# Reordered first-sequence norm/transpose pipeline and re-paced weight conversion at kernel start

A Trainium2 kernel in raw Bass for eight cores, reviewed for correctness before it was run.

## The reference

~~~python
import jax, jax.numpy as jnp
from jax import lax
import numpy as np
D_MODEL = 2048
BATCH = 16
SEQ = 2048
DEPTH = 1
HEAD_DIM = 128
ATTN_PATTERNS = ((128, 1), (512, 4), (2048, 16))
N_GROUPS = len(ATTN_PATTERNS)
HEADS_PER_GROUP = 4
ATTN_QKV = N_GROUPS * HEADS_PER_GROUP * HEAD_DIM
ATTN_OUT = HEADS_PER_GROUP * HEAD_DIM
BLK = 128
CONV_WIDTH = 1024
CONV_K = 3
MEM_LEN = 256
MEM_HEADS = 4
MEM_HEAD_DIM = 256
MEM_W = MEM_HEADS * MEM_HEAD_DIM
N_BRANCH = 3
EPS = 1e-6
SPLIT_SIZES = (ATTN_QKV, ATTN_QKV, ATTN_QKV, ATTN_OUT,
               CONV_WIDTH, CONV_WIDTH, CONV_WIDTH, CONV_WIDTH,
               MEM_W, MEM_W, N_BRANCH * D_MODEL)
IN_COLS = int(sum(SPLIT_SIZES))
SPLIT_IDX = [int(i) for i in np.cumsum(SPLIT_SIZES)[:-1]]
kernel_name = "hybrid_dilated_attn_shortconv_memory_gated_merge"
def rms_norm(t, g):
    tf = t.astype(jnp.float32)
    y = tf * lax.rsqrt(jnp.mean(tf * tf, axis=-1, keepdims=True) + EPS) * g.astype(jnp.float32)
    return y.astype(t.dtype)
def banded_causal_attn(q, k, v, span):
    N, L, H, E = q.shape
    nb = -(-L // BLK)
    pad = nb * BLK - L
    q = jnp.pad(q, ((0, 0), (0, pad), (0, 0), (0, 0)))
    k = jnp.pad(k, ((0, 0), (BLK, pad), (0, 0), (0, 0)))
    v = jnp.pad(v, ((0, 0), (BLK, pad), (0, 0), (0, 0)))
    qb = q.reshape(N, nb, BLK, H, E)
    def two_blocks(t):
        t = t.reshape(N, nb + 1, BLK, H, E)
        return jnp.concatenate([t[:, :-1], t[:, 1:]], axis=2)
    kb, vb = two_blocks(k), two_blocks(v)
    s = jnp.einsum('nbqhe,nbkhe->nbhqk', qb.astype(jnp.float32), kb.astype(jnp.float32)) * (E ** -0.5)
    qpos = jnp.arange(BLK)[:, None] + BLK
    kpos = jnp.arange(2 * BLK)[None, :]
    rel = qpos - kpos
    band = (rel >= 0) & (rel <= span)
    valid = (jnp.arange(nb)[:, None] * BLK + kpos - BLK) >= 0
    mask = band[None] & valid[:, None, :]
    s = jnp.where(mask[None, :, None], s, -jnp.inf)
    m = jnp.max(s, axis=-1, keepdims=True)
    p = jnp.exp(s - m)
    den = jnp.sum(p, axis=-1, keepdims=True)
    o = jnp.einsum('nbhqk,nbkhe->nbqhe', p / den, vb.astype(jnp.float32))
    lse = (m + jnp.log(den))[..., 0]
    o = o.reshape(N, nb * BLK, H, E)[:, :L]
    lse = lse.transpose(0, 1, 3, 2).reshape(N, nb * BLK, H)[:, :L]
    return o, lse
def dilated_causal_attn(q, k, v, window, dilation):
    B, S, H, E = q.shape
    L = S // dilation
    def to_classes(t):
        return t.reshape(B, L, dilation, H, E).transpose(0, 2, 1, 3, 4).reshape(B * dilation, L, H, E)
    o, lse = banded_causal_attn(to_classes(q), to_classes(k), to_classes(v), window // dilation)
    o = o.reshape(B, dilation, L, H, E).transpose(0, 2, 1, 3, 4).reshape(B, S, H, E)
    lse = lse.reshape(B, dilation, L, H).transpose(0, 2, 1, 3).reshape(B, S, H)
    return o, lse
def setup_inputs(seed: int = 0) -> dict:
    key = jax.random.key(seed)
    ks = jax.random.split(key, 16)
    f32 = jnp.float32
    def w(k, shape, fan_in):
        return jax.random.normal(k, shape, f32) * (fan_in ** -0.5)
    def gain(k, shape):
        return 1.0 + 0.02 * jax.random.normal(k, shape, f32)
    return {
        "x": jax.random.normal(ks[0], (BATCH, SEQ, D_MODEL), f32),
        "mem": jax.random.normal(ks[1], (BATCH, MEM_LEN, D_MODEL), f32),
        "norm_g": gain(ks[2], (D_MODEL,)),
        "mem_norm_g": gain(ks[3], (D_MODEL,)),
        "w_in": w(ks[4], (D_MODEL, IN_COLS), D_MODEL),
        "attn_q_norm": gain(ks[5], (N_GROUPS, HEAD_DIM)),
        "attn_k_norm": gain(ks[6], (N_GROUPS, HEAD_DIM)),
        "conv_w": w(ks[7], (CONV_K, CONV_WIDTH), CONV_K),
        "mem_w_kv": w(ks[8], (D_MODEL, 2 * MEM_W), D_MODEL),
        "mem_q_norm": gain(ks[9], (MEM_HEAD_DIM,)),
        "mem_k_norm": gain(ks[10], (MEM_HEAD_DIM,)),
        "w_br_attn": w(ks[11], (ATTN_OUT, D_MODEL), ATTN_OUT),
        "w_br_conv": w(ks[12], (CONV_WIDTH, D_MODEL), CONV_WIDTH),
        "w_br_mem": w(ks[13], (MEM_W, D_MODEL), MEM_W),
        "w_out": w(ks[14], (D_MODEL, D_MODEL), D_MODEL),
    }
def reference(x, mem, norm_g, mem_norm_g, w_in, attn_q_norm, attn_k_norm, conv_w,
              mem_w_kv, mem_q_norm, mem_k_norm, w_br_attn, w_br_conv, w_br_mem, w_out):
    B, S, D = x.shape
    for _layer in range(DEPTH):
        h = rms_norm(x, norm_g)
        proj = jnp.einsum('bsd,dc->bsc', h, w_in)
        (q, k, v, z_attn, conv_b, conv_c, conv_v, z_conv,
         mem_q, z_mem, gates) = jnp.split(proj, SPLIT_IDX, axis=-1)
        q = q.reshape(B, S, N_GROUPS, HEADS_PER_GROUP, HEAD_DIM)
        k = k.reshape(B, S, N_GROUPS, HEADS_PER_GROUP, HEAD_DIM)
        v = v.reshape(B, S, N_GROUPS, HEADS_PER_GROUP, HEAD_DIM)
        outs, lses = [], []
        for g, (window, dilation) in enumerate(ATTN_PATTERNS):
            qg = rms_norm(q[:, :, g], attn_q_norm[g])
            kg = rms_norm(k[:, :, g], attn_k_norm[g])
            o, lse = dilated_causal_attn(qg, kg, v[:, :, g], window, dilation)
            outs.append(o)
            lses.append(lse)
        alpha = jax.nn.softmax(jnp.stack(lses, axis=0), axis=0)
        a = jnp.sum(alpha[..., None] * jnp.stack(outs, axis=0), axis=0)
        a = a.reshape(B, S, ATTN_OUT).astype(x.dtype) * jax.nn.silu(z_attn)
        u = conv_c * conv_v
        y = sum(conv_w[j] * jnp.pad(u, ((0, 0), (j, 0), (0, 0)))[:, :S] for j in range(CONV_K))
        c = conv_b * y * jax.nn.silu(z_conv)
        mh = rms_norm(mem, mem_norm_g)
        mkv = jnp.einsum('bmd,dc->bmc', mh, mem_w_kv)
        mk, mv = jnp.split(mkv, 2, axis=-1)
        M = mem.shape[1]
        mq = rms_norm(mem_q.reshape(B, S, MEM_HEADS, MEM_HEAD_DIM), mem_q_norm)
        mk = rms_norm(mk.reshape(B, M, MEM_HEADS, MEM_HEAD_DIM), mem_k_norm)
        mv = mv.reshape(B, M, MEM_HEADS, MEM_HEAD_DIM)
        ms = jnp.einsum('bshe,bmhe->bhsm', mq.astype(jnp.float32), mk.astype(jnp.float32)) * (MEM_HEAD_DIM ** -0.5)
        mp = jax.nn.softmax(ms, axis=-1)
        mo = jnp.einsum('bhsm,bmhe->bshe', mp, mv.astype(jnp.float32))
        mo = mo.reshape(B, S, MEM_W).astype(x.dtype) * jax.nn.silu(z_mem)
        gt = jax.nn.sigmoid(gates.astype(jnp.float32).reshape(B, S, N_BRANCH, D)).astype(x.dtype)
        merged = (gt[:, :, 0] * jnp.einsum('bsc,cd->bsd', a, w_br_attn)
                  + gt[:, :, 1] * jnp.einsum('bsc,cd->bsd', c, w_br_conv)
                  + gt[:, :, 2] * jnp.einsum('bsc,cd->bsd', mo, w_br_mem))
        x = x + jnp.einsum('bsd,de->bse', merged, w_out)
    return x
~~~

## The kernel before

This version passed the check below.

Parts that the change does not touch are left out, as marked.

~~~python
import contextlib
import numpy as np
import ml_dtypes
import concourse.bass as bass
import concourse.mybir as mybir
from concourse.bass_utils import run_bass_kernel_spmd
F32 = mybir.dt.float32
BF16 = mybir.dt.bfloat16
AF = mybir.ActivationFunctionType
ALU = mybir.AluOpType
S = 2048
D = 2048
NKC = 16
INC = 17408
EPS = 1e-6
NW = 6
DEPTH = NW - 1
C_Q, C_K, C_V, C_ZA = 0, 1536, 3072, 4608
C_CB, C_CC, C_CV, C_CZ = 5120, 6144, 7168, 8192
C_MQ, C_MZ, C_G = 9216, 10240, 11264
DIL = (1, 4, 16)
class _Op:
# ... lines 23 to 35 left out
class Prog:
    ENGS = ("pe", "act", "dve", "pool", "sp")
# ... lines 38 to 40 left out
    def op(self, eng, fn, reads=(), writes=()):
# ... lines 42 to 44 left out
        o.eng, o.fn, o.reads, o.writes, o.is_dma = eng, fn, _parts(reads), _parts(writes), False
        o.token = None
        o.pre = None
        self.ops.append(o)
    def dma(self, eng, fn, chan, reads=(), writes=()):
# ... lines 50 to 55 left out
        R = len(chan.sems)
        o.token = (chan.sems[n % R], 16 * (n // R + 1))
        o.pre = (chan.sems[n % R], 16 * (n // R)) if n >= R else None
        self.ops.append(o)
    def analyze(self, eng_sems, epoch=4096):
# ... lines 61 to 108 left out
    def emit(self, eng_name, eng):
        waited = {}
        for o in self.ops:
            if o.eng != eng_name:
                continue
            toks = [self.ops[d].token for d in o.deps]
            if o.pre is not None:
                toks.append(o.pre)
            for sem, val in toks:
# ... lines 118 to 126 left out
def build(nseq=2, debug=False):
    nc = bass.Bass("TRN2", target_bir_lowering=False)
    def din(name, shape, dt=F32):
        return nc.dram_tensor(name, list(shape), dt, kind="ExternalInput").ap()
# ... lines 131 to 149 left out
    y = nc.dram_tensor("y", [nseq, S, D], F32, kind="ExternalOutput").ap()
    dbg = None
    if debug:
        dbg = nc.dram_tensor("dbg", [128, 36 * 2048], BF16, kind="ExternalOutput").ap()
    def dscr(name, nblk, nk):
        return nc.dram_tensor(name, [nblk, 128, nk, 128], BF16, kind="Internal").ap()
    ws = {
# ... lines 157 to 161 left out
        "out": nc.dram_tensor("ws_out", [16, 128, 4, 512], BF16, kind="Internal").ap(),
    }
    mts = nc.dram_tensor("mts", [4, 128, 16, 512], BF16, kind="Internal").ap()
# ... lines 165 to 174 left out
    with es:
        def sb(name, shape, dt):
            return es.enter_context(nc.sbuf_tensor(name, list(shape), dt))
        hT = sb("hT", [128, 16, 2048], BF16)
        bo = sb("bo", [128, 20, 2048], BF16)
        Db = sb("Db", [128, 4, 2048], BF16)
        wp = sb("wp", [128, NW, 2048], BF16)
        tmp = sb("tmp", [128, 7, 512], F32)
        ub = sb("ub", [128, 2, 514], F32)
# ... lines 184 to 189 left out
        gq = sb("gq", [128, 3], F32)
        gk = sb("gk", [128, 3], F32)
        gmq = sb("gmq", [128, 2], F32)
        gmk = sb("gmk", [128, 2], F32)
        cw = sb("cw", [128, 3, 8], F32)
        sml = sb("sml", [128, 16], F32)
        psb = [es.enter_context(nc.psum_tensor("ps%d" % i, [128, 512], F32)) for i in range(8)]
        def sem(name):
            return es.enter_context(nc.semaphore(name))
        eng_sems = {e: [sem("s_%s_%d" % (e, i)) for i in range(6)] for e in ("pe", "act", "dve", "pool")}
        eng_sems["sp"] = []
        ch_w = _Chan([sem("c_w%d" % i) for i in range(NW)])
        ch_cv = _Chan([sem("c_cv%d" % i) for i in range(8)])
        ch_x = _Chan([sem("c_x%d" % i) for i in range(4)])
        ch_st = _Chan([sem("c_st%d" % i) for i in range(4)])
        ch_n = _Chan([sem("c_n%d" % i) for i in range(4)])
        ch_m = _Chan([sem("c_m%d" % i) for i in range(4)])
        ch_c = _Chan([sem("c_c%d" % i) for i in range(4)])
        def emit_all(P, plan):
            ps_idle = list(range(8))
            def ps_alloc():
                assert ps_idle, "all psum banks live"
                return ps_idle.pop(0)
            def ps_free(i):
                assert i not in ps_idle
                ps_idle.append(i)
            def PSB(i):
                return ("ps", i)
            def T(i):
                return tmp[:, i, :]
            def TB(i):
                return tmp[:, i, :].bitcast(BF16)
            def TK(i):
                return ("tmp", i)
            def BO(j, c=None):
                return ("bo", j) if c is None else ("bo", j, c)
            def mm(out, lhsT, rhs, start, stop, reads, writes):
                P.op("pe", lambda e: e.matmul(out, lhsT, rhs, start=start, stop=stop, skip_group_check=True),
                     reads, writes)
            def act(out, in_, func, reads, writes, scale=None, bias=None, accum_out=None):
                kw = {}
                if scale is not None:
                    kw["scale"] = scale
                if bias is not None:
                    kw["bias"] = bias
                if accum_out is not None:
                    kw["accum_out"] = accum_out
                P.op("act", lambda e: e.activation(out=out, in_=in_, func=func, **kw), reads, writes)
            def tt(eng, out, in0, in1, op, reads, writes):
                P.op(eng, lambda e: e.tensor_tensor(out=out, in0=in0, in1=in1, op=op), reads, writes)
            def stt(out, in0, scalar, in1, op0, op1, reads, writes):
                P.op("dve", lambda e: e.scalar_tensor_tensor(out=out, in0=in0, scalar=scalar, in1=in1,
                                                             op0=op0, op1=op1), reads, writes)
            def ts(eng, out, in0, scalar1, op0, reads, writes):
                P.op(eng, lambda e: e.tensor_scalar(out=out, in0=in0, scalar1=scalar1, scalar2=None, op0=op0),
                     reads, writes)
            def cp(eng, out, in_, reads, writes):
                if eng == "act":
                    P.op("act", lambda e: e.activation(out=out, in_=in_, func=AF.Copy), reads, writes)
                else:
                    P.op(eng, lambda e: e.tensor_copy(out=out, in_=in_), reads, writes)
            wst = {"req": [], "issued": 0, "consumed": 0, "conv": 0, "cap": NW, "gate": []}
            CONV_AHEAD = 32
            def w_convert_upto(n):
                paced = wst["cap"] + 3 * max(0, wst["consumed"] - NW) // 2
                while wst["conv"] < min(len(plan), n, paced):
                    for (name, j) in plan[wst["conv"]]:
                        convert(name, j, wst["gate"])
                    wst["conv"] += 1
            def w_issue(n):
                desc = plan[n]
                slot = n % NW
                off = 0
                for (name, j) in desc:
                    nk = wnk[name]
                    dst = wp[:, slot, off * 128:(off + nk) * 128]
                    src = ws[name][j].rearrange("p k c -> p (k c)")
                    P.dma("sp", lambda e, dst=dst, src=src: e.dma_start(out=dst, in_=src), ch_w,
                          reads=[("ws", name, j)], writes=[("w", slot)])
                    off += nk
            def w_prefetch(limit):
                w_convert_upto(limit + CONV_AHEAD - NW)
                while wst["issued"] < min(len(plan), limit):
                    w_issue(wst["issued"])
                    wst["issued"] += 1
            def wget_group(descs, hold=0):
                descs = [tuple(d) for d in descs]
                if P.dry:
                    wst["req"].extend(descs)
                    return [(None, None)] * len(descs)
                n0 = wst["consumed"]
                assert len(descs) <= NW
                for i, d in enumerate(descs):
                    assert plan[n0 + i] == d, (n0 + i, plan[n0 + i], d)
                w_convert_upto(n0 + CONV_AHEAD)
                while wst["issued"] < min(len(plan), n0 + NW - hold):
                    w_issue(wst["issued"])
                    wst["issued"] += 1
                wst["consumed"] += len(descs)
                out = []
                for i in range(len(descs)):
                    slot = (n0 + i) % NW
                    out.append((wp[:, slot, :].rearrange("p (k c) -> p k c", c=128), ("w", slot)))
                return out
            def wget(*desc):
                return wget_group([desc])[0]
            conv_done = set()
            def convert(name, j, gate):
                if (name, j) in conv_done:
                    return
                conv_done.add((name, j))
                dst = ws[name][j]
                src = wsrc[name][j // 4, j % 4] if name == "out" else wsrc[name][j]
                P.dma("pool", lambda e: e.dma_start(out=dst, in_=src), ch_cv, reads=gate, writes=[("ws", name, j)])
            def cdma(dst, src, key):
                P.dma("sp", lambda e: e.dma_start(out=dst, in_=src, allow_slow_non_contiguous=True), ch_c, writes=[key])
            def constants():
                with nc.allow_non_contiguous_dma(reason="tiny const loads"):
                    cdma(gq[:], attn_q_norm.rearrange("g e -> e g"), "gq")
                    cdma(gk[:], attn_k_norm.rearrange("g e -> e g"), "gk")
                    cdma(m01[:], c_m01, "m01")
                    cdma(m2[:], c_m2, "m2")
                    cdma(m0[:], c_m0, "m0")
                    cdma(cw[:], conv_w.rearrange("j (c p) -> p j c", p=128), "cw")
                    cdma(gmq[:], mem_q_norm.rearrange("(e p) -> p e", p=128), "gmq")
                    cdma(gmk[:], mem_k_norm.rearrange("(e p) -> p e", p=128), "gmk")
            if not P.dry:
                cdma(ident[:], c_ident, "ident")
                P.op("dve", lambda e: e.memset(ones[:], 1.0), writes=["ones"])
            def norm_transpose(tiles, xslots, eng, first):
                nx = len(xslots)
                xs = [bo[:, k:k + 2, :].rearrange("p a b -> p (a b)").bitcast(F32) for k in xslots]
                xk = [[BO(k), BO(k + 1)] for k in xslots]
                if first:
                    gb, gbk = bo[:, 8:10, :].rearrange("p a b -> p (a b)").bitcast(F32), [BO(8), BO(9)]
                else:
                    gb, gbk = tmp[:, 0:4, :].rearrange("p a b -> p (a b)"), [TK(k) for k in range(4)]
                hb = [Db[:, 0, :], Db[:, 1, :]]
                hbk = [[("mT", k) for k in range(4)], [("mT", k) for k in range(4, 8)]]
                nt = len(tiles)
                chan = ch_n if eng == "pool" else ch_x
                def load(i):
                    src = tiles[i][0]
                    P.dma(eng, lambda e, s3=i % nx, src=src: e.dma_start(out=xs[s3], in_=src), chan, writes=xk[i % nx])
                def gain(i):
                    gvec = tiles[i][1]
                    if i == 0 or tiles[i - 1][1] is not gvec:
                        P.dma(eng, lambda e: e.dma_start(out=gb, in_=gvec.partition_broadcast(128)), chan, writes=gbk)
                def stats(i):
                    s3, s = i % nx, i % 2
                    ssq = sml[:, s:s + 1]
                    lnv = sml[:, 2 + s:3 + s]
                    rstd = sml[:, 4 + s:5 + s]
                    act(hb[s], xs[s3], AF.Square, xk[s3], hbk[s] + [("ssq", s)], accum_out=ssq)
                    act(lnv, ssq, AF.Ln, [("ssq", s)], [("lnv", s)], scale=1.0 / D, bias=EPS)
                    act(rstd, lnv, AF.Exp, [("lnv", s)], [("rstd", s)], scale=-0.5)
                def scaled(i):
                    s3, s = i % nx, i % 2
                    rstd = sml[:, 4 + s:5 + s]
                    stt(hb[s], xs[s3], rstd, gb, ALU.mult, ALU.mult, xk[s3] + gbk + [("rstd", s)], hbk[s])
                def turned(i):
                    s = i % 2
                    dstT, col, dst_keys = tiles[i][2:5]
                    for half in range(2):
                        b_ = ps_alloc()
                        pv = psb[b_][:].bitcast(BF16)
                        for q in range(8):
                            kc = half * 8 + q
                            o_ = pv[:, q * 128:(q + 1) * 128]
                            i_ = hb[s][:, kc * 128:(kc + 1) * 128]
                            P.op("pe", lambda e, o_=o_, i_=i_: e.transpose(o_, i_, ident[:]),
                                 hbk[s] + ["ident"], [PSB(b_)])
                        dst = dstT[:, half * 8:(half + 1) * 8, col:col + 128]
                        srcp = pv.rearrange("p (q t) -> p q t", t=128)
                        cp("act" if half == 0 else "dve", dst, srcp, [], [PSB(b_)] + dst_keys[half])
                        ps_free(b_)
                gain(0)
                for i in range(min(nx, nt)):
                    load(i)
                yield
                for i in range(nt + 1):
                    if i >= 1:
                        turned(i - 1)
                    if first:
                        yield
                    if i < nt:
                        if i:
                            gain(i)
                        stats(i)
                        scaled(i)
                        if i + nx < nt:
                            load(i + nx)
                    yield
            def HT(*cs):
                return [("hT", half, c) for half in range(2) for c in cs]
            def proj_fm(wv, wk, c):
                b_ = ps_alloc()
                for kc in range(NKC):
                    mm(psb[b_][:], wv[:, kc, :], hT[:, kc, c * 512:(c + 1) * 512], kc == 0, kc == NKC - 1,
                       [wk] + HT(c), [PSB(b_)])
                return b_
            def rms_a(banks, t_sq):
                sqv = TB(t_sq)
                for i, b_ in enumerate(banks):
                    act(sqv[:, i * 512:(i + 1) * 512], psb[b_][:], AF.Square, [], [PSB(b_), TK(t_sq)])
            def rms_b1(banks, t_sq):
                sqv = TB(t_sq)
                n = len(banks)
                sb_ = ps_alloc()
                for i in range(n):
                    mm(psb[sb_][:], ones[:], sqv[:, i * 512:(i + 1) * 512], i == 0, i == n - 1,
                       ["ones", TK(t_sq)], [PSB(sb_)])
                return sb_
            def rms_b2(banks, sb_, gains, outs, out_keys, ndim, t_r, view=None):
                view = view or (lambda a: a)
                act(T(t_r), psb[sb_][:], AF.Ln, [], [PSB(sb_), TK(t_r)], scale=1.0 / ndim, bias=EPS)
                ps_free(sb_)
                act(T(t_r), T(t_r), AF.Exp, [], [TK(t_r)], scale=-0.5)
                for i, b_ in enumerate(banks):
                    stt(outs[i], view(psb[b_][:]), gains[i], view(T(t_r)), ALU.mult, ALU.mult,
                        [TK(t_r)] + gains_keys, [PSB(b_)] + out_keys[i])
                    ps_free(b_)
            pend = []
            def flush_pending():
                todo = pend[:]
                del pend[:]
                for f in todo:
                    f()
            rr = {"n": 0}
            def qk_chunk(wv, wk, c, gain, dst, out_key):
                out, view = dst
                b_ = proj_fm(wv, wk, c)
                flush_pending()
                k = rr["n"] % 2
                rr["n"] += 1
                t_sq, t_r = (0, 1) if k == 0 else (5, 4)
                rms_a([b_], t_sq)
                def fin():
                    sb_ = rms_b1([b_], t_sq)
                    rms_b2([b_], sb_, [gain], [out], [out_key], 128, t_r, view)
                pend.append(fin)
            gains_keys = ["gq", "gk", "gmq", "gmk"]
            def silu_exp(zb, t):
                act(T(t), psb[zb][:], AF.Exp, [], [PSB(zb), TK(t)], scale=-1.0)
                act(T(t), T(t), AF.Ln, [], [TK(t)], bias=1.0)
                act(T(t), T(t), AF.Exp, [], [TK(t)], scale=-1.0)
            ykeys = []
            MK = [("mT", k) for k in range(4)]
            MV = [("mT", k) for k in range(4, 8)]
            def memrows(si):
                if si == 0:
                    return bo[:, 10:12, :].rearrange("p a b -> p (a b)").rearrange("p (k t) -> p k t", t=256), [BO(10), BO(11)]
                return (Db[:, 2:4, :].rearrange("p a b -> p (a b)").rearrange("p (k t) -> p k t", t=256),
                        [("mT", k) for k in range(8, 16)])
            def norms(si, xslots, eng):
                mhT, MH = memrows(si)
                tiles = [(x[si, i * 128:(i + 1) * 128, :], norm_g, hT, i * 128, [[("hT", 0, i // 4)], [("hT", 1, i // 4)]])
                         for i in range(16)]
                tiles += [(mem[si, i * 128:(i + 1) * 128, :], mem_norm_g, mhT, i * 128, [MH, MH]) for i in range(2)]
                return norm_transpose(tiles, xslots, eng, si == 0)
            for si in range(nseq):
# ... lines 451 to 503 left out
                def conv_block(j, wts):
                    (wZ, kZ), (wB, kB), (wC, kC), (wV, kV) = wts
                    for c in range(4):
# ... lines 507 to 513 left out
                        ps_free(bZ)
                        yield
                        bB = proj_fm(wB, kB, c)
                        tt("dve", T(3), psb[bB][:], T(3), ALU.mult, [], [PSB(bB), TK(3)])
                        ps_free(bB)
                        yield
                        bC = proj_fm(wC, kC, c)
                        cp("act", u[:, 2:514], psb[bC][:], [], [PSB(bC), uk])
                        ps_free(bC)
                        yield
                        bV = proj_fm(wV, kV, c)
                        tt("dve", u[:, 2:514], psb[bV][:], u[:, 2:514], ALU.mult, [], [PSB(bV), uk])
# ... lines 526 to 531 left out
                        tt("pool", bo[:, 4 + j, c * 512:(c + 1) * 512], T(2), T(3), ALU.mult, [TK(2), TK(3)],
                           [BO(4 + j)])
                        yield
                sqt, mqt = Db[:, 2, 0:1024], Db[:, 2, 1024:2048]
                pts = [Db[:, 3, 0:1024], Db[:, 3, 1024:2048]]
                MSQ, MMQ = [("mT", 8), ("mT", 9)], [("mT", 10), ("mT", 11)]
                MP = [[("mT", 12), ("mT", 13)], [("mT", 14), ("mT", 15)]]
# ... lines 539 to 571 left out
                    for e in range(2):
                        for mt in range(2):
                            mm(psb[mob[e]][:], mv[:, mt, mh * 256 + e * 128:mh * 256 + (e + 1) * 128],
                               pT[:, mt * 512:(mt + 1) * 512], mt == 0, mt == 1, MV + pk, [PSB(mob[e])])
                    act(T(1), psb[dnb][:], AF.Ln, [], [PSB(dnb), TK(1)])
                    ps_free(dnb)
                    u["mob"] = mob
                def mem_z(u):
                    u["zb"] = []
                    for e in range(2):
                        zb = proj_fm(u["wz"][e][0], u["wz"][e][1], u["c"])
                        u["zb"].append(zb)
                        act(T(2 + e), psb[zb][:], AF.Exp, [], [PSB(zb), TK(2 + e)], scale=-1.0)
                        act(T(2 + e), T(2 + e), AF.Ln, [], [TK(2 + e)], bias=1.0)
                def mem_gate(u):
                    mh, c = u["mh"], u["c"]
                    cs = slice(c * 512, (c + 1) * 512)
                    for e in range(2):
                        t = 2 + e
                        tt("dve", T(t), T(t), T(1), ALU.add, [TK(1)], [TK(t)])
                        act(T(t), T(t), AF.Exp, [], [TK(t)], scale=-1.0)
                    for e in range(2):
                        t, zb, mb = 2 + e, u["zb"][e], u["mob"][e]
                        tt("dve", T(t), psb[zb][:], T(t), ALU.mult, [], [PSB(zb), TK(t)])
                        ps_free(zb)
                        tt("dve", bo[:, 12 + mh * 2 + e, cs], psb[mb][:], T(t), ALU.mult, [TK(t)],
                           [PSB(mb), BO(12 + mh * 2 + e)])
                        ps_free(mb)
                def mem_wq(mh, hold):
                    return wget_group([[("in", (C_MQ + mh * 256 + e * 128) // 128)] for e in range(2)], hold=hold)
                MEMSTEPS = (((mem_keys, 0), (mem_keys, 1)), ((mem_keys, 2), (mem_keys, 3), (mem_vals, 0)),
                            ((mem_vals, 1),))
                def qk_dst(g, which, row, c):
                    if g == 0:
                        if which:
                            return row[:, c * 512:(c + 1) * 512], None
                        v = row[:, c * 512:(c + 1) * 512].rearrange("p (r i) -> p i r", r=4)
                        return v, lambda a: a.rearrange("p (i r) -> p i r", r=4)
                    d = DIL[g]
                    v = row.rearrange("p (r i) -> p i r", r=d)[:, c * 512 // d:(c + 1) * 512 // d, :]
                    return v, lambda a: a.rearrange("p (i r) -> p i r", r=d)
                for h in range(4):
                    if si == 0 and h:
                        for f_, k_ in MEMSTEPS[h - 1]:
                            f_(k_)
                    qT = [bo[:, 12 + g, :] for g in range(3)]
                    kT = [bo[:, 15 + g, :] for g in range(3)]
                    Vt = [v_.rearrange("p (j e) -> p j e", e=128) for v_ in (bo[:, 18, :], bo[:, 19, :], Db[:, 2, :])]
                    VK = [[BO(18)], [BO(19)], [("mT", k_) for k_ in range(8, 12)]]
                    szc = Db[:, 3, :]
                    ZK = [("mT", k_) for k_ in range(12, 16)]
                    if si == 0 and h == 0:
                        wqk = wget_group([[("in", (cb_ + g * 512) // 128)] for g in range(3) for cb_ in (C_Q, C_K)],
                                         hold=NW)
                        if not P.dry:
                            nrm = norms(0, (0, 2, 4, 6), "sp")
                            next(nrm)
                            constants()
                            for i in range(4):
                                next(nrm)
                                next(nrm)
                                w_prefetch(i + 1)
                            next(nrm)
                            for c in range(4):
                                wst["gate"] = [("hT", 1, c)]
                                wst["cap"] = NW + 1 + 3 * c
                                w_convert_upto(CONV_AHEAD)
                                for i, (wv, wk) in enumerate(wqk):
                                    g, which = i // 2, i % 2
                                    qk_chunk(wv, wk, c, (gq, gk)[which][:, g:g + 1],
                                             qk_dst(g, which, (qT, kT)[which][g], c),
                                             [BO((12, 15)[which] + g)])
                                    if c == 0:
                                        w_prefetch(min(NW, i + 5))
                                    if c == 3:
                                        w_prefetch(NW + i + 1)
                                    if 0 < i < 5:
                                        next(nrm, None)
                                    if i < 4:
                                        next(nrm, None)
                    for g in range(3):
                        for which, cbase, dst, gn, gkey in ((0, C_Q, qT[g], gq, "gq"), (1, C_K, kT[g], gk, "gk")):
                            if si == 0 and h == 0:
                                continue
                            wv, wk = wget(("in", (cbase + g * 512 + h * 128) // 128))
                            if P.dry:
                                continue
                            for c in range(4):
                                qk_chunk(wv, wk, c, gn[:, g:g + 1], qk_dst(g, which, dst, c),
                                         [BO((12 if which == 0 else 15) + g)])
                        wv, wk = wget(("in", (C_V + g * 512 + h * 128) // 128))
                        if P.dry:
                            continue
                        d = DIL[g]
                        nbg_ = 16 // d
                        for jg in range(4):
                            b_ = ps_alloc()
                            for jj in range(4):
                                j = jg * 4 + jj
                                r, blk = j // nbg_, j % nbg_
                                st = blk * 128 * d + r
                                for kc in range(NKC):
                                    mm(psb[b_][:, jj * 128:(jj + 1) * 128], hT[:, kc, st:st + 127 * d + 1:d],
                                       wv[:, kc, :], jj == 0 and kc == 0, jj == 3 and kc == NKC - 1,
                                       [wk] + HT(*((jg,) if d == 1 else (jj,) if d == 4 else range(4))), [PSB(b_)])
                            flush_pending()
                            cp("act" if jg % 2 == 0 else "dve", Vt[g][:, jg * 4:(jg + 1) * 4, :],
                               psb[b_][:].rearrange("p (j e) -> p j e", e=128), [], [PSB(b_)] + VK[g])
                            ps_free(b_)
                    wv, wk = wget(("in", (C_ZA + h * 128) // 128))
                    if P.dry:
                        convw(2 * h)
                        convw(2 * h + 1)
                        if h == 3:
                            mem_wq(0, 4)
                        continue
                    for c in range(4):
                        b_ = proj_fm(wv, wk, c)
                        flush_pending()
                        silu_exp(b_, 2 + c % 2)
                        tt("dve", szc[:, c * 512:(c + 1) * 512], psb[b_][:], T(2 + c % 2), ALU.mult, [TK(2 + c % 2)],
                           [PSB(b_)] + ZK)
                        ps_free(b_)
                    P2 = [TB(6)[:, 0:1024], pc[:]]
                    P2K = [TK(6), "pc"]
                    def as_blocks(v):
                        return v.rearrange("p (b r i) -> p b r i", r=4, i=32)
                    def fronts2():
                        out = []
                        for i in range(4):
                            sc = [(j * 128, 128, kT[2][:, r * 128:(r + 1) * 128], qT[2][:, r * 128:(r + 1) * 128])
                                  for j, r in enumerate(range(4 * i, 4 * i + 4))]
                            out.append((sc, P2[i // 2][:, (i % 2) * 512:(i % 2) * 512 + 512], P2K[i // 2], m2[:], "m2", 2))
                        return out
                    def by_class(b, r0, n):
                        return b[:, r0 * 128:(r0 + n) * 128]
                    def by_block(b, b0, n):
                        return b.rearrange("p (r b i) -> p b r i", r=4, b=4)[:, b0:b0 + n]
                    def back2(c):
                        vals, sums = [], []
# ... lines 712 to 719 left out
                    def job0(c, p_, pv_, key):
                        b0 = 4 * c + 2 * p_
                        K = lambda b: kT[0][:, b * 128:(b + 1) * 128]
                        Q = lambda b, n: by_block(qT[0][:, c * 512:(c + 1) * 512], b - 4 * c, n)
                        B = lambda b, n: lambda a: by_block(a, b, n)
# ... lines 725 to 757 left out
                    for f_ in fronts2():
                        fronts.append(f_)
                        backs.append(None)
                    for c in range(4):
                        for kind in range(4):
# ... lines 763 to 781 left out
                    def job_back(idx):
                        if backs[idx] is None:
                            return
                        c, parts, opens, closes = backs[idx]
# ... lines 786 to 788 left out
                        for pi, (vals, sums, g_) in enumerate(parts):
                            first, last = opens and pi == 0, closes and pi == len(parts) - 1
                            for i, (pos, va, rhs, key) in enumerate(vals):
                                mm(pos(psb[numb][:]), va, rhs, first and i == 0, last and i == len(vals) - 1,
                                   [key] + VK[g_], [PSB(numb)])
                            for i, (pos, rhs, key) in enumerate(sums):
                                mm(pos(psb[denb][:]), ones[:], rhs, first and i == 0, last and i == len(sums) - 1,
                                   [key, "ones"], [PSB(denb)])
                        if closes:
# ... lines 798 to 807 left out
                    NJ = len(fronts)
                    def attention():
                        for idx in range(NJ + 2):
                            if idx < NJ:
                                job_front(idx)
                            if idx >= 2:
                                job_back(idx - 2)
                            yield
                    steps = attention()
                    for j in (2 * h, 2 * h + 1):
# ... lines 818 to 820 left out
                        for n_, _ in enumerate(conv_block(j, wc)):
                            next(steps, None)
                            if j == 7 and n_ == 10:
                                prev = {"n": 0, "mh": 0, "c": 0, "wq": wqs}
# ... lines 825 to 856 left out
                if debug and si == 0 and not P.dry:
                    P.dma("sp", lambda e: e.dma_start(out=dbg[:, 0:16 * 2048], in_=hT[:].rearrange("p a b -> p (a b)")),
                          ch_st, reads=HT(0, 1, 2, 3), writes=["dbg0"])
                    P.dma("sp", lambda e: e.dma_start(out=dbg[:, 16 * 2048:36 * 2048],
# ... lines 861 to 871 left out
                for dc in range(16):
                    n0 = wst["consumed"]
                    wts = wget_group([[("in", (C_G + br * 2048 + dc * 128) // 128)] for br in range(3)]
                                     + [[("ba", dc), ("bc", dc)], [("bm", dc)]])
# ... lines 876 to 878 left out
                    for c in range(4):
                        cs = slice(c * 512, (c + 1) * 512)
                        gb_ = []
                        for br in range(3):
                            gb_.append(proj_fm(wts[br][0], wts[br][1], c))
                            if c == 3:
                                w_prefetch(n0 + br + 1 + NW)
                        while late:
                            late.pop(0)()
# ... lines 888 to 893 left out
                        if c == 3:
                            w_prefetch(n0 + 4 + NW)
                        for k in range(8):
                            mm(psb[ab[2]][:], wM[:, k, :], bo[:, 12 + k, cs], k == 0, k == 7, [kM, BO(12 + k, c)],
                               [PSB(ab[2])])
                        if c == 3:
                            w_prefetch(n0 + 5 + NW)
                        for br in range(3):
                            act(T(br), psb[gb_[br]][:], AF.Sigmoid, [], [PSB(gb_[br]), TK(br)])
# ... lines 903 to 925 left out
                EDGES = [(0, 1)] + [(t,) for t in range(2, 13)] + [(13, 14, 15)]
                for nbk in range(4):
                    n0 = wst["consumed"]
                    wo = wget_group([[("out", nbk * 4 + q)] for q in range(4)])
                    if P.dry:
                        continue
                    for seg in EDGES:
                        obs = [ps_alloc() for _ in seg]
                        for q in range(4):
# ... lines 935 to 940 left out
                            if seg[-1] == 15:
                                w_prefetch(n0 + q + 1 + NW)
                        for t, ob in zip(seg, obs):
                            n = nbk * 16 + t
# ... lines 945 to 954 left out
                            if n % 3 == 0 and n != 3:
                                next(nxt, None)
                for _ in nxt:
                    pass
            if not P.dry:
                P.op("sp", lambda e: e.nop(), reads=ykeys + ["dbg0", "dbg1"], writes=[])
            return wst["req"]
        plan = emit_all(Prog(dry=True), None)
        P = Prog(dry=False)
        emit_all(P, plan)
# ... lines 965 to 982 left out
def _consts():
    bf = ml_dtypes.bfloat16
    k = np.arange(128)[:, None]
    q = np.arange(128)[None, :]
    prev = (k >= q).astype(np.float32)
    cur = (k <= q).astype(np.float32)
# ... lines 989 to 998 left out
_WNAMES = ("norm_g", "mem_norm_g", "w_in", "attn_q_norm", "attn_k_norm", "conv_w", "mem_w_kv",
           "mem_q_norm", "mem_k_norm", "w_br_attn", "w_br_conv", "w_br_mem", "w_out")
def kernel(**inputs):
# ... lines 1002 to 1004 left out
    B = x.shape[0]
# ... lines 1006 to 1018 left out
~~~

## The change

The start of the first sequence is restructured so that the tensor engine gets useful work sooner. The sixteen x tiles are normalised and transposed in batches of four, with two tiles prepared ahead of each transpose, so a batch completes exactly one 512-column chunk of `hT`. The f32-to-bf16 weight conversions on the pool queue start with three blocks instead of six. They are then released more slowly, gated on `hT` progress, so that they compete less with the x loads for DMA bandwidth.

~~~diff
--- before.py
+++ after.py
@@ -247,9 +247,9 @@
                 if eng == "act":
                     P.op("act", lambda e: e.activation(out=out, in_=in_, func=AF.Copy), reads, writes)
                 else:
                     P.op(eng, lambda e: e.tensor_copy(out=out, in_=in_), reads, writes)
-            wst = {"req": [], "issued": 0, "consumed": 0, "conv": 0, "cap": NW, "gate": []}
+            wst = {"req": [], "issued": 0, "consumed": 0, "conv": 0, "cap": 3, "gate": []}
             CONV_AHEAD = 32
             def w_convert_upto(n):
                 paced = wst["cap"] + 3 * max(0, wst["consumed"] - NW) // 2
                 while wst["conv"] < min(len(plan), n, paced):
@@ -362,24 +362,36 @@
                         dst = dstT[:, half * 8:(half + 1) * 8, col:col + 128]
                         srcp = pv.rearrange("p (q t) -> p q t", t=128)
                         cp("act" if half == 0 else "dve", dst, srcp, [], [PSB(b_)] + dst_keys[half])
                         ps_free(b_)
+                def prepared(i):
+                    if i:
+                        gain(i)
+                    stats(i)
+                    scaled(i)
+                    if i + nx < nt:
+                        load(i + nx)
+                load(0)
                 gain(0)
-                for i in range(min(nx, nt)):
+                for i in range(1, min(nx, nt)):
                     load(i)
                 yield
+                if first:
+                    for i in range(0, nt, 4):
+                        n = min(4, nt - i)
+                        for k in range(n + 2):
+                            if k >= 2:
+                                turned(i + k - 2)
+                                yield
+                            if k < n:
+                                prepared(i + k)
+                                yield
+                    return
                 for i in range(nt + 1):
                     if i >= 1:
                         turned(i - 1)
-                    if first:
-                        yield
                     if i < nt:
-                        if i:
-                            gain(i)
-                        stats(i)
-                        scaled(i)
-                        if i + nx < nt:
-                            load(i + nx)
+                        prepared(i)
                     yield
             def HT(*cs):
                 return [("hT", half, c) for half in range(2) for c in cs]
             def proj_fm(wv, wk, c):
@@ -629,13 +641,14 @@
                             constants()
                             for i in range(4):
                                 next(nrm)
                                 next(nrm)
+                                wst["gate"] = [("hT", 1, 0)]
+                                wst["cap"] = 3 + i
                                 w_prefetch(i + 1)
-                            next(nrm)
                             for c in range(4):
                                 wst["gate"] = [("hT", 1, c)]
-                                wst["cap"] = NW + 1 + 3 * c
+                                wst["cap"] = NW + (0, 1, 3, 5)[c]
                                 w_convert_upto(CONV_AHEAD)
                                 for i, (wv, wk) in enumerate(wqk):
                                     g, which = i // 2, i % 2
                                     qk_chunk(wv, wk, c, (gq, gk)[which][:, g:g + 1],
@@ -644,11 +657,9 @@
                                     if c == 0:
                                         w_prefetch(min(NW, i + 5))
                                     if c == 3:
                                         w_prefetch(NW + i + 1)
-                                    if 0 < i < 5:
-                                        next(nrm, None)
-                                    if i < 4:
+                                    for _ in range((1, 1, 2, 2, 1, 1)[i]):
                                         next(nrm, None)
                     for g in range(3):
                         for which, cbase, dst, gn, gkey in ((0, C_Q, qT[g], gq, "gq"), (1, C_K, kT[g], gk, "gk")):
                             if si == 0 and h == 0:
~~~

## The check

The check is the build for the chip, then a run in the instruction-level simulator with its race detector on. The run must end, and the outputs must be finite and agree with the reference within bounds. The ways it can end:

A. it passes
B. a data race: two accesses to the same memory (SBUF, PSUM or DRAM) that nothing orders, a PSUM bank conflict among them
C. a semaphore race: a wait that different increments can meet, or an increment or clear that is not ordered with a wait and can change what the wait sees
D. deadlock or hang: instructions wait on each other for ever, whether the build finds the cycle, the simulator stops, or the run times out
E. NaN or inf turns up in an output or on the way
F. wrong values: finite, but they differ from the reference by more than the check allows
G. a read of memory that was never written or still holds another tile's data, or an access out of bounds
H. the build refuses the kernel: no space, an operand or instruction that the hardware rules do not allow, or a check of the builder such as low-precision accumulation
I. the chip stops the program with an error

## The review, before the run

**Order of the generator (safe).** With `first`, a full batch gives 8 yields: prep0, prep1, turned0, prep2, turned1, prep3, turned2, turned3.
- One `next` covers the loads. The four-trip loop takes 8 more, so tiles 0–3 are emitted before chunk c=0 reads `hT`.
- The tuple `(1, 1, 2, 2, 1, 1)` sums to 8, so each c emits exactly the batch for c+1.
- The memory batch of two tiles needs 4 yields. It finishes inside c=3, and `next(nrm, None)` absorbs the rest.

**Scratch reuse (safe).** `hb`, `ssq`, `lnv` and `rstd` have two slots. prep(i+2) is emitted after turned(i), and the keys order them. The x slots are reloaded only after `scaled(i)`. `gain(16)` rewrites `gb` after `scaled(15)`, ordered by `gbk`. The later-sequence path keeps the old order of its main loop; only its first x load now comes before `gain(0)`.

**PSUM (safe).** `turned` holds one bank at a time, and a pending `qk_chunk` adds one or two. That is far below eight.

**New gate (safe, perhaps slow).** Converts gated on `("hT", 1, 0)` between transposes make the next copy into that chunk wait for the convert. This forms a chain, not a cycle.

**Weight scratch in DRAM (least trust).** `w_issue(n)` reads `ws[name][j]` and declares `reads=[("ws", name, j)]`. That protects the read only if `convert` was recorded earlier. Nothing asserts `conv > n`; only the pacing numbers guarantee it:

`paced = wst["cap"] + 3 * max(0, wst["consumed"] - NW) // 2`

The opening group sets `consumed` to 6, so the second term is zero until the first V fetch.
- Four-trip loop: caps 3, 4, 5, 6 against limits 1, 2, 3, 4. Safe.
- c=0: cap 6, limits 5 and 6. Safe.
- c=1 and c=2: caps 7 and 9, nothing issued. Safe.
- c=3: `wst["cap"] = NW + (0, 1, 3, 5)[c]` gives 11. `w_prefetch(NW + i + 1)` reaches limit 12 at i=5. `w_convert_upto(38)` stops at 11, so entries 0–10 are converted. The loop `while wst["issued"] < min(len(plan), limit)` still issues entry 11.

The old cap here was `NW + 1 + 3 * c` = 16, which covered it.

The shortfall continues for two more fetches:
- n0=6: paced 11, issue bound 12. Entry 11 has already been issued.
- n0=7: paced 11 + 3//2 = 12, issue bound 13. Entry 11 is converted too late, and entry 12 is issued unconverted.
- n0=8: paced 14, issue bound 14. Safe from here; at n0=10, paced is 17 against 16.

The plan is six q/k blocks (0–5), three V (6–8), z_attn (9), then the first `convw` group (10–13). Entries 11 and 12 are therefore two of the four weight blocks of convolution block 0. They appear nowhere earlier in the plan, so `conv_done` does not cover them.

Because the read is recorded first, the later convert sees it as write-after-read and should wait for the load. This gives an ordered wrong sequence, so the race detector has no reason to complain. There is no cycle either, since the load waits only on its `wp` slot and the convert on the load.

The load copies never-written `Internal` DRAM, which the simulator fills with NaN, into two `wp` slots. `proj_fm` in `conv_block(0, ...)` multiplies those weights in. The NaN reaches `bo[:, 4]`, then the `w_br_conv` contraction, then every d_model column of `y` for sequence 0. The root cause is an unwritten read; the likely visible symptom is NaN.

**Shapes and dtypes (safe).** No access pattern, dtype or engine assignment changes, so the build should accept it.

A 6%, B 4%, C 1%, D 2%, E 50%, F 8%, G 27%, H 1%, I 1%

Forecast: E.

## The result

The version produced NaN or inf.

~~~text
NonfiniteError: ws_in has 262144 nan elements, 100%
~~~

## The repair

A later version passed the same check. Against the failing version:

~~~diff
--- before.py
+++ after.py
@@ -641,19 +641,19 @@
                             constants()
                             for i in range(4):
                                 next(nrm)
                                 next(nrm)
                                 wst["gate"] = [("hT", 1, 0)]
                                 wst["cap"] = 3 + i
                                 w_prefetch(i + 1)
                             for c in range(4):
                                 wst["gate"] = [("hT", 1, c)]
-                                wst["cap"] = NW + (0, 1, 3, 5)[c]
+                                wst["cap"] = NW + (0, 1, 3, 6)[c]
                                 w_convert_upto(CONV_AHEAD)
                                 for i, (wv, wk) in enumerate(wqk):
                                     g, which = i // 2, i % 2
                                     qk_chunk(wv, wk, c, (gq, gk)[which][:, g:g + 1],
                                              qk_dst(g, which, (qT, kT)[which][g], c),
                                              [BO((12, 15)[which] + g)])
                                     if c == 0:
                                         w_prefetch(min(NW, i + 5))
                                     if c == 3:
~~~

## Why

The fault is in the pacing of weight conversions against weight loads. `convert` writes the bf16 scratch `ws`, and `w_issue(n)` loads plan entry n from it. The load is safe only if the convert was recorded first. Nothing asserts this. Both sides are limits on a count, and the change lowered one of them too far:

`wst["cap"] = NW + (0, 1, 3, 5)[c]`

At c=3 the cap is 11. The opening group has set `consumed` to 6, so the second term of `paced = wst["cap"] + 3 * max(0, wst["consumed"] - NW) // 2` is zero. At i=5 of that trip `w_prefetch(NW + i + 1)` has limit 12. It first calls `w_convert_upto(38)`, which stops at `paced` = 11, so entries 0 to 10 are converted. The issue loop is bounded only by `min(len(plan), limit)`, so it also issues entry 11.

The shortfall lasts two more fetches:

| fetch | paced | issue bound | effect |
|---|---|---|---|
| n0=6 | 11 | 12 | nothing new; 11 is already issued |
| n0=7 | 12 | 13 | 11 converted late; 12 issued unconverted |
| n0=8 | 14 | 14 | 12 and 13 converted; 13 safe |

From n0=8 `paced` grows by 1.5 per block consumed, rounded down, against 1, and stays level or ahead.

By the dry-run order, entries 0–5 are q/k, 6–8 are V and 9 is z_attn. Entries 10–13 then belong to the first `convw`, whose body is left out. The load of entry 11 finds no earlier writer of its key, so it reads an `Internal` tensor region never written, which the simulator fills with NaN.

The tool's count fits: 128 × 16 × 128 = 262144 is one block of 16 chunks, exactly one `wp` slot, and "100%" fits a block of which no element had been written. The name `ws_in` fits a block with name "in". The report names the scratch itself and not an output.

The repair changes one number, 5 to 6, so the cap at c=3 is 12. Conversion against issue is then 12 against 12 at i=5 and at n0=6, 13 against 13 at n0=7, and 15 against 14 at n0=8. Every convert is recorded before its load, and the read then depends on the write through `("ws", name, j)`. This is a cure, since the data is now written before it is read. It has no slack at these three points, nor at c=0 from i=1 on, where cap and limit are both 6, and no assert in the printed code guards them.

The reordered generator, the `prepared` helper, the initial cap of 3 and the per-chunk `next` counts stand unchanged in the passing version, so they did not cause the failure. A sturdier form would assert `n < wst["conv"]` in `w_issue`, or stop the issue loop at `wst["conv"]` and also assert that each fetched entry has been issued before it is used, since a held-back load would leave old data in its `wp` slot; not run.

The message does not name the block. That it was entry 11 rests on the arithmetic. The run also does not show that entry 12 would have failed next.

## On a chip

Yes, it can do harm: the load would copy whatever bytes lie in that part of `ws_in` into a weight slot, and the late convert would not repair the copy already made, so the projection using it would run on those bytes, with no wait in the code shown to stop it. This rests on the code; what an unwritten `Internal` tensor holds on a chip, or whether leftovers of an earlier launch could hide the fault, is not shown.

## The review in hindsight

The forecast was right in letter and cause. The deciding step was to put the two limits side by side: "`w_convert_upto(38)` stops at 11" while `w_prefetch(NW + i + 1)` "reaches limit 12 at i=5". It noticed that `reads=[("ws", name, j)]` protects the read only if the writer was recorded earlier, and it followed the counts to the fetch where they recover.

Two small points remain, neither an error in the counts. It said the pacing term is zero "until the first V fetch"; that fetch itself, at n0=6, still sees zero, as its own next lines show, and the term first counts at n0=7. It also traced the NaN through `proj_fm` and `bo[:, 4]` to `y`, while the tool already objected to `ws_in`. The weight given to G, an unwritten read, described the same event.

## What to carry to other kernels

When a producer and a consumer are paced by separate counters, tabulate both at every call after any change to a cap, and look for the first point where the consumer's bound exceeds the producer's. Stop at no round number: here the shortfall was one block. A dependency tracker that works in program order cannot protect a read recorded before its write, so assert that the producer's count is ahead at each consumer call; where the consumer is instead held back to that count, check too that what it skipped is done before its result is used.
